# Matrix product with RMS normalisation of each row, scaled by gamma

A Trainium2 kernel in Tile, and a series of changes to it. Each change is traced through the code, then its result is given.

The kernel multiplies two 2048 by 2048 matrices on TensorE in sixteen row blocks, divides each row by its root mean square and multiplies by gamma. Blocks 0 to 3 are streamed with `a` and `b` in BF16; blocks 2 and 3 in the right half and all later pairs use seven Strassen products in place of eight. Later blocks are loaded by GpSimd DMAs into two `a32` slots, scaled per row by a power of two into FP16, transposed into `at_even` or `at_odd`, and multiplied while hooks between products prepare the next pair. ScalarE squares the results into `msq`, VectorE combines the products and scales most of the rows, and the Sync queue stores them, except one quarter of the last block, which the ScalarE queue stores. The framework orders every read and write of a tile in the order of the code and makes a new tile's first write wait for the last access to the earlier tile in its slot.

## The reference

~~~python
import numpy as np
def setup_inputs():
    m, k, n = 2048, 2048, 2048
    return {
        "a": np.random.randn(m, k).astype(np.float32),
        "b": np.random.randn(k, n).astype(np.float32),
        "gamma": np.random.randn(n).astype(np.float32),
        "eps": np.float32(1e-5),
    }
def reference(a: np.ndarray, b: np.ndarray, gamma: np.ndarray, eps: np.float32) -> np.ndarray:
    x = np.matmul(a, b)
    rms = np.sqrt(np.mean(x ** 2, axis=-1, keepdims=True) + eps)
    return (gamma * x / rms).astype(np.float32)
import numpy as _np_drawn
_drawn = setup_inputs
def setup_inputs():
    _np_drawn.random.seed(86419146)
    return _drawn()
~~~

## The kernel

This version passes the check below.

~~~python
from contextlib import ExitStack
import concourse.bass as bass
import concourse.tile as tile
from concourse import bass_utils, mybir
from concourse._compat import with_exitstack
from concourse.masks import make_identity
FP32 = mybir.dt.float32
BF16 = mybir.dt.bfloat16
FP16 = mybir.dt.float16
I32 = mybir.dt.int32
ACTF = mybir.ActivationFunctionType
ALU = mybir.AluOpType
@with_exitstack
def kernel_body(
    ctx: ExitStack,
    tc: tile.TileContext,
    a: bass.AP,
    b: bass.AP,
    gamma: bass.AP,
    eps: float,
    out: bass.AP,
):
    nc = tc.nc
    P = 128
    M, K = a.shape
    _, N = b.shape
    KT = K // P
    KP = KT // 2
    W2 = 2 * P
    MB = M // P
    CH = 512
    NCH = N // CH
    HALF = N // 2
    HB = 4
    NG = MB // 2
    G0 = HB // 2
    ctx.enter_context(tc.manual_schedule())
    consts = ctx.enter_context(tc.tile_pool(name="consts", bufs=1))
    a_pool = ctx.enter_context(tc.tile_pool(name="a_pool", bufs=2))
    sq_pool = ctx.enter_context(tc.tile_pool(name="sq_pool", bufs=1))
    stat_pool = ctx.enter_context(tc.tile_pool(name="stat_pool", bufs=4))
    msq_pool = ctx.enter_context(tc.tile_pool(name="msq_pool", bufs=8))
    ps_t = ctx.enter_context(tc.tile_pool(name="ps_t", bufs=1, space=bass.MemoryType.PSUM))
    ps_a = ctx.enter_context(tc.tile_pool(name="ps_a", bufs=7, space=bass.MemoryType.PSUM))
    inv_sqrt_n = 1.0 / float(N) ** 0.5
    early = consts.tile([P, 6 * 2048], BF16, name="early")
    head_at = consts.tile([P, KT, HB, P], BF16, name="head_at")
    raw = [[consts.tile([P, 2, HALF], BF16, name=f"b_{j}_{kp}") for kp in range(KP)]
           for j in range(2)]
    t_left = consts.tile([P, 3, KP, CH], BF16, name="t_left")
    t_right = early.rearrange("p (s k n) -> p s k n", s=3, k=KP)
    sums = [t_left, t_right]
    a0f = early[:, 0:2048].bitcast(FP32).rearrange("p (r k) -> p r k", r=HB)
    b0f = [early[:, 2048 + t * 2048:2048 + (t + 1) * 2048].bitcast(FP32) for t in range(2)]
    NAH = 6
    ah_slot = [early[:, 6144 + s * 1024:6144 + (s + 1) * 1024].rearrange("p (r k) -> p r k", r=HB)
               for s in range(NAH)]
    at_even = consts.tile([P, 2, KT, P], FP16, name="at_even")
    at_odd = (head_at.rearrange("p t r m -> p (t r m)").bitcast(FP16)
              [:, 0:2 * K].rearrange("p (b t m) -> p b t m", b=2, t=KT))
    x_slot = [consts.tile([P, HALF], FP32, name=f"x_{n}") for n in range(8)]
    spare = head_at.rearrange("p t r m -> p (t r m)")[:, K:2 * K].bitcast(FP32)
    spare = [spare[:, 0:CH], consts.tile([P, CH], FP32, name="t_first")]
    def a16_slot(mb):
        flat = head_at.rearrange("p t r m -> p (t r m)").bitcast(FP16)
        return flat[:, (2 + mb % 2) * K:(3 + mb % 2) * K]
    s_sum = {s: consts.tile([P, KP, P], FP16, name=f"s_{s}") for s in (1, 2, 5, 6, 7)}
    def at(mb):
        return (at_even, at_odd)[(mb // 2) % 2][:, mb % 2]
    nc.sync.dma_start(out=a0f, in_=a[0:HB * P, 0:W2].rearrange("(r p) k -> p r k", p=P))
    for t in range(2):
        nc.scalar.dma_start(out=b0f[t], in_=b[t * P:(t + 1) * P, 0:HALF])
    def ah(kp):
        return ah_slot[(kp - 1) % NAH]
    def load_b(j, kp):
        nc.gpsimd.dma_start(
            out=raw[j][kp],
            in_=b[kp * W2:(kp + 1) * W2, j * HALF:(j + 1) * HALF].rearrange(
                "(t p) n -> p t n", p=P))
    def load_head(kp):
        nc.gpsimd.dma_start(
            out=ah(kp),
            in_=a[0:HB * P, kp * W2:(kp + 1) * W2].rearrange("(r p) k -> p r k", p=P))
        load_b(0, kp)
    a32 = {}
    def load_half(mb, h):
        if h == 0:
            a32[mb] = a_pool.tile([P, K], FP32, name="a32")
        nc.gpsimd.dma_start(out=a32[mb][:, h * HALF:(h + 1) * HALF],
                            in_=a[mb * P:(mb + 1) * P, h * HALF:(h + 1) * HALF])
    def load_block(mb):
        a32[mb] = a_pool.tile([P, K], FP32, name="a32")
        nc.gpsimd.dma_start(out=a32[mb], in_=a[mb * P:(mb + 1) * P, :])
    pace = consts.tile([P, 1], FP32, name="pace")
    def wait_for(src):
        nc.gpsimd.tensor_copy(out=pace, in_=src)
    load_head(1)
    identity_f = t_left[:, 2, KP - 1, 0:2 * P].bitcast(FP32)
    make_identity(nc, identity_f)
    for kp in range(2, 4):
        load_head(kp)
    warm = sq_pool.tile([P, 2 * CH], BF16, name="sq")
    nc.vector.memset(warm, 0.0)
    nc.vector.memset(pace, 1.0)
    nc.scalar.activation(out=pace, in_=pace, func=ACTF.Sqrt)
    identity = consts.tile([P, P], BF16, name="identity")
    nc.vector.tensor_copy(out=identity, in_=identity_f)
    identity_h = consts.tile([P, P], FP16, name="identity_h")
    nc.vector.tensor_copy(out=identity_h, in_=identity_f)
    warm_bank = ps_a.tile([P, CH], FP32, name="acc")
    for _ in range(11):
        nc.tensor.matmul(warm_bank, warm[:, 0:P], warm[:, 0:CH], start=True, stop=True)
    gamma_sb = consts.tile([P, N], FP32, name="gamma_sb")
    def transpose_first():
        bank = [ps_t.tile([P, CH], FP32, name="tbank"), ps_a.tile([P, CH], FP32, name="acc")]
        view = [b.rearrange("p (r m) -> p r m", r=HB) for b in bank]
        for t in range(2):
            for r in range(HB):
                nc.tensor.matmul(view[t][:, r, :], a0f[:, r, t * P:(t + 1) * P], identity_f,
                                 is_transpose=True, start=(r == 0), stop=(r == HB - 1))
        for t in range(2):
            cast_first = [lambda: nc.vector.tensor_copy(out=raw[0][0][:, t, :CH],
                                                        in_=b0f[t][:, :CH]),
                          lambda: nc.scalar.copy(out=raw[0][0][:, t, CH:], in_=b0f[t][:, CH:])]
            move = [lambda h=h: nc.vector.tensor_copy(
                out=head_at[:, t, 2 * h:2 * h + 2, :], in_=view[t][:, 2 * h:2 * h + 2, :])
                for h in range(2)]
            for work in (cast_first + move if t == 0 else move + cast_first):
                work()
    def transpose_head(kp):
        bank = ps_t.tile([P, CH], FP32, name="tbank")
        view = bank.bitcast(BF16).rearrange("p (t r m) -> p t r m", t=2, r=HB)
        for t in range(2):
            for r in range(HB):
                nc.tensor.matmul(
                    view[:, t, r, :], ah(kp)[:, r, t * P:(t + 1) * P], identity,
                    is_transpose=True,
                    start=(t == 0 and r == 0), stop=(t == 1 and r == HB - 1),
                )
        nc.vector.tensor_copy(out=head_at[:, 2 * kp:2 * kp + 2, :, :], in_=view)
    a16 = {}
    def transpose_half(mb, g, own_bank):
        if own_bank:
            bank = ps_t.tile([P, CH], FP32, name="tbank")
        else:
            bank = ps_a.tile([P, CH], FP32, name="acc")
        view = bank.bitcast(FP16).rearrange("p (g m) -> p g m", m=P)
        for n in range(8):
            kt = g * 8 + n
            nc.tensor.matmul(
                view[:, n, :], a16[mb][:, kt * P:(kt + 1) * P], identity_h,
                is_transpose=True, start=(n == 0), stop=(n == 7),
            )
        return view
    def take_transposed(mb, g, view, copy):
        copy(out=at(mb)[:, g * 8:(g + 1) * 8, :], in_=view)
    def transpose_dma(mb):
        nc.sync.dma_start_transpose(at(mb), a16[mb])
    msq = {}
    n_sq = {}
    def new_msq(mb):
        msq[mb] = msq_pool.tile([P, NCH + 1], FP32, name="msq")
        n_sq[mb] = 0
    for mb in range(HB):
        new_msq(mb)
        nc.gpsimd.memset(msq[mb][:, NCH - 1:NCH], 0.0)
        nc.gpsimd.memset(msq[mb][:, NCH:], float(eps))
    norm = {}
    factor = {}
    def row_norm(mb):
        n2 = stat_pool.tile([P, 2], FP32, name="n2")
        for h in range(2):
            junk = sq_pool.tile([P, 2 * CH], BF16, name="sq")
            nc.scalar.activation(out=junk, in_=a32[mb][:, h * HALF:(h + 1) * HALF],
                                 func=ACTF.Square, scale=2.0 ** -8, accum_out=n2[:, h:h + 1])
        norm[mb] = stat_pool.tile([P, 1], FP32, name="norm")
        nc.scalar.activation(out=norm[mb], in_=n2[:, 0:1], func=ACTF.Sqrt, bias=n2[:, 1:2],
                             scale=1.0)
    def row_factor(mb):
        s = stat_pool.tile([P, 1], FP32, name="s")
        nc.vector.tensor_scalar_max(out=s, in0=norm.pop(mb), scalar1=1e-18)
        nc.vector.reciprocal(out=s, in_=s)
        nc.vector.tensor_single_scalar(out=s.bitcast(I32), in_=s.bitcast(I32),
                                       scalar=0x7F800000, op=ALU.bitwise_and)
        new_msq(mb)
        nc.vector.tensor_scalar(out=msq[mb][:, NCH:], in0=s, scalar1=s, scalar2=float(eps),
                                op0=ALU.mult, op1=ALU.mult)
        factor[mb] = s
    def row_apply(mb):
        a16[mb] = a16_slot(mb)
        if mb < HB + 2:
            nc.vector.tensor_scalar_mul(out=a16[mb], in0=a32.pop(mb), scalar1=factor.pop(mb))
        else:
            nc.scalar.activation(out=a16[mb], in_=a32.pop(mb), func=ACTF.Copy,
                                 scale=factor.pop(mb))
    def quarter(g, r, c):
        if g < G0:
            return head_at[:, c::2, 2 * g + r, :]
        return at(2 * g + r)[:, c::2, :]
    def sum_of(g, s):
        return s_sum[s].bitcast(BF16) if g < G0 else s_sum[s]
    def a_sums(g, which, lo=0, hi=KP):
        a11, a12, a21, a22 = (quarter(g, r, c) for r in range(2) for c in range(2))
        terms = {1: (a11, a22, ALU.add), 2: (a21, a22, ALU.add), 5: (a11, a12, ALU.add),
                 6: (a21, a11, ALU.subtract), 7: (a12, a22, ALU.subtract)}
        for s in which:
            x, y, op = terms[s]
            nc.vector.tensor_tensor(out=sum_of(g, s)[:, lo:hi, :], in0=x[:, lo:hi, :],
                                    in1=y[:, lo:hi, :], op=op)
    def b_quarter(j, kp, r, c):
        return raw[j][kp][:, r, c * CH:(c + 1) * CH]
    def b_sums(j, kp):
        b11, b12, b21, b22 = (b_quarter(j, kp, r, c) for r in range(2) for c in range(2))
        for n, (x, y, op) in enumerate(((b11, b22, ALU.add), (b12, b22, ALU.subtract),
                                        (b21, b11, ALU.subtract))):
            nc.vector.tensor_tensor(out=sums[j][:, n, kp, :], in0=x, in1=y, op=op)
    def b_sums_in_place(j, kp):
        flat = raw[j][kp].rearrange("p t n -> p (t n)").rearrange("p (q n) -> p q n", q=4)
        nc.vector.tensor_tensor(out=flat[:, 1:3, :], in0=flat[:, 1:3, :], in1=flat[:, 0::3, :],
                                op=ALU.add)
    def product_matmul(g, j, m, bank, kp, start=True):
        lhsT = {3: quarter(g, 0, 0), 4: quarter(g, 1, 1)}[m] if m in (3, 4) else sum_of(g, m)
        rhs = {1: lambda: sums[j][:, 0, kp, :], 2: lambda: b_quarter(j, kp, 0, 0),
               3: lambda: sums[j][:, 1, kp, :], 4: lambda: sums[j][:, 2, kp, :],
               5: lambda: b_quarter(j, kp, 1, 1), 6: lambda: b_quarter(j, kp, 0, 1),
               7: lambda: b_quarter(j, kp, 1, 0)}[m]()
        nc.tensor.matmul(bank, lhsT[:, kp, :], rhs,
                         start=(start and kp == 0), stop=(kp == KP - 1),
                         skip_group_check=not start)
    def product(g, j, m, bank, start=True, within={}):
        for kp in range(KP):
            for work in within.get(kp, ()):
                work()
            product_matmul(g, j, m, bank, kp, start)
    x_half = {}
    n_x = [0]
    def square(mb, src):
        c = n_sq[mb]
        n_sq[mb] += 1
        sq = sq_pool.tile([P, 2 * CH], BF16, name="sq")
        nc.scalar.activation(out=sq[:, 0:CH], in_=src, func=ACTF.Square,
                             scale=inv_sqrt_n, accum_out=msq[mb][:, c:c + 1])
    def square_half(mb, h):
        c = n_sq[mb]
        n_sq[mb] += 1
        sq = sq_pool.tile([P, 2 * CH], BF16, name="sq")
        nc.scalar.activation(out=sq, in_=x_tile(mb, h), func=ACTF.Square,
                             scale=inv_sqrt_n, accum_out=msq[mb][:, c:c + 1])
    def x_tile(mb, h):
        if (mb, h) not in x_half:
            n = n_x[0]
            n_x[0] += 1
            if n < 8:
                slot = n
            else:
                g = n // 4
                slot = ((0, 4, 1, 5), (0, 1, 4, 5))[g // 2 % 2 == 0][n % 4] + 2 * (g % 2)
            x_half[mb, h] = x_slot[slot]
        return x_half[mb, h]
    def x_chunk(mb, c):
        return x_tile(mb, c // 2)[:, (c % 2) * CH:(c % 2 + 1) * CH]
    rms_of = {}
    def take_rms(mb):
        tot = stat_pool.tile([P, 1], FP32, name="tot")
        nc.vector.reduce_sum(out=tot, in_=msq.pop(mb), axis=mybir.AxisListType.X)
        rms_of[mb] = stat_pool.tile([P, 1], FP32, name="rms")
        nc.scalar.activation(out=rms_of[mb], in_=tot, func=ACTF.Sqrt)
    def inverse(rms):
        r = stat_pool.tile([P, 1], FP32, name="r")
        nc.vector.reciprocal(out=r, in_=rms)
        return r
    def inverse_rms(last, partial):
        rms = stat_pool.tile([P, 1], FP32, name="rms")
        nc.scalar.activation(out=rms, in_=last, func=ACTF.Sqrt, bias=partial, scale=1.0)
        return inverse(rms)
    def rows(mb, lo, hi):
        return out[mb * P:(mb + 1) * P, lo:hi]
    inverse_of = {}
    def scale(mb, order=(0, 1)):
        if mb not in inverse_of:
            if mb not in rms_of:
                take_rms(mb)
            inverse_of[mb] = inverse(rms_of.pop(mb))
        for h in order:
            x = x_half[mb, h]
            nc.vector.scalar_tensor_tensor(
                out=x, in0=x, scalar=inverse_of[mb], in1=gamma_sb[:, h * HALF:(h + 1) * HALF],
                op0=ALU.mult, op1=ALU.mult)
    def store(mb, order=(0, 1)):
        for h in order:
            nc.sync.dma_start(out=rows(mb, h * HALF, (h + 1) * HALF), in_=x_half.pop((mb, h)))
    def finish(mb, order=(0, 1)):
        for h in order:
            scale(mb, (h,))
            store(mb, (h,))
    def head_rhs(c, kt):
        return raw[c // 2][kt // 2][:, kt % 2, (c % 2) * CH:(c % 2 + 1) * CH]
    def head_matmul(bank, r, c, kt):
        nc.tensor.matmul(bank, head_at[:, kt, r, :], head_rhs(c, kt),
                         start=(kt == 0), stop=(kt == KT - 1))
    def new_bank():
        return ps_a.tile([P, CH], FP32, name="acc")
    later = [("b", kp) for kp in range(KP)] + [("a", n) for n in range(4)]
    def load_later(n):
        for _ in range(min(n, len(later))):
            kind, which = later.pop(0)
            load_b(1, which) if kind == "b" else load_half(HB + which // 2, which % 2)
    def stream(groups, kp, before=(), when=None):
        order = [(g, kt) for kt in (2 * kp, 2 * kp + 1) for g in groups]
        if kp == KP - 1 or (kp == 0 and not before):
            order.sort(key=lambda x: groups.index(x[0]))
        for n, (g, kt) in enumerate(order):
            if n == (when or len(groups)):
                for work in before:
                    work()
            if kt == 0:
                banks[g] = new_bank()
            head_matmul(banks[g], *g, kt)
    def stream_in_parts(g, kp):
        part = ps_t.tile([P, CH], FP32, name="tbank")
        for t in range(2):
            nc.tensor.matmul(part, head_at[:, 2 * kp + t, g[0], :], head_rhs(g[1], 2 * kp + t),
                             start=(t == 0), stop=(t == 1))
        x = x_chunk(*g)
        if kp == 0:
            nc.scalar.copy(out=x, in_=part)
        else:
            nc.vector.tensor_tensor(out=x, in0=part, in1=x, op=ALU.add)
    def evict(groups, on_vector):
        for n, g in enumerate(groups):
            copy = nc.vector.tensor_copy if n in on_vector else nc.scalar.copy
            copy(out=x_chunk(*g), in_=banks[g])
    PAIR = G0 - 1
    groups1 = [(r, c) for r in range(HB) for c in range(2)][:-1]
    last1 = (HB - 1, 1)
    banks = {}
    for r in range(HB):
        x_tile(r, 0)
    early_sums = {4: ((2,), 0, 6), 5: ((5,), 0, 7), 6: ((1,), 0, KP)}
    transpose_first()
    for kp in range(KP):
        if kp + 4 < KP:
            load_head(kp + 4)
        else:
            load_later(1)
        before = [lambda: transpose_head(kp + 1)] if kp + 1 < KP else []
        if kp in early_sums:
            before.append(lambda: a_sums(PAIR, *early_sums[kp]))
        stream(groups1, kp, before, len(groups1) + 5 if kp == 0 else None)
        if kp == KP - 1:
            evict(groups1, (1, 3, 5))
        stream_in_parts(last1, kp)
        if kp > 0:
            b_sums(0, kp - 1)
        if 0 < kp < KP - 2:
            b_sums_in_place(0, kp - 1)
    load_later(2)
    squares = groups1 + [last1]
    plain = [(r, c) for r in range(2) for c in (2, 3)]
    pair = {}
    def pair_matmul(m, kp):
        if kp == 0:
            pair[m] = new_bank()
        product_matmul(PAIR, 1, m, pair[m], kp)
    def stream_right(kp):
        order = [(g, kt) for kt in (2 * kp, 2 * kp + 1) for g in plain]
        if kp in (0, KP - 1):
            order.sort(key=lambda x: plain.index(x[0]))
        if kp == KP - 1:
            for m in (2, 5):
                pair_matmul(m, kp)
            pair_matmul(1, kp - 1)
        for g, kt in order:
            if kt == 0:
                banks[g] = new_bank()
            head_matmul(banks[g], *g, kt)
        if kp < KP - 1:
            for m in (2, 5):
                pair_matmul(m, kp)
            if kp > 0:
                pair_matmul(1, kp - 1)
        else:
            pair_matmul(1, kp)
    for kp in range(KP):
        load_later(1)
        b_sums(1, kp)
        stream_right(kp)
        square(squares[kp][0], x_chunk(*squares[kp]))
        if kp > 0:
            b_sums_in_place(1, kp - 1)
        if kp == 0:
            b_sums(0, KP - 1)
            b_sums_in_place(0, KP - 3)
        if kp == 1:
            b_sums_in_place(0, KP - 2)
            b_sums_in_place(0, KP - 1)
        if kp == 2:
            a_sums(PAIR, (2,), 6, KP)
            a_sums(PAIR, (5,), 7, KP)
        if kp in (3, 4):
            a_sums(PAIR, ((7, 6)[kp - 3],))
    nc.gpsimd.dma_start(out=gamma_sb, in_=gamma.partition_broadcast(P))
    load_block(HB + 2)
    load_block(HB + 3)
    r2, r3 = HB - 2, HB - 1
    for r in range(HB):
        x_tile(r, 1)
    x11, x12, x21, x22 = (x_chunk(r, c) for r in (r2, r3) for c in (2, 3))
    nc.scalar.copy(out=x22, in_=pair[2])
    nc.vector.tensor_tensor(out=x22, in0=pair[5], in1=x22, op=ALU.add)
    evict(plain, (2, 3))
    b_sums_in_place(1, KP - 1)
    product(PAIR, 1, 4, pair[2], start=False)
    row_norm(HB)
    row_norm(HB + 1)
    nc.vector.tensor_tensor(out=x22, in0=pair[1], in1=x22, op=ALU.subtract)
    row_factor(HB)
    product(PAIR, 1, 3, pair[5], start=False)
    row_apply(HB)
    nc.scalar.copy(out=x21, in_=pair[2])
    row_factor(HB + 1)
    row_apply(HB + 1)
    p7 = new_bank()
    turned = {}
    def turn(mb, g):
        turned[mb, g] = transpose_half(mb, g, g == 0)
    product(PAIR, 1, 7, p7, within={5: [lambda: turn(HB, 0)]})
    turn(HB, 1)
    for g in range(2):
        take_transposed(HB, g, turned[HB, g], nc.scalar.copy)
    nc.scalar.copy(out=x12, in_=pair[5])
    p6 = new_bank()
    product(PAIR, 1, 6, p6)
    a_sums(G0, (5,))
    for g in range(2):
        turn(HB + 1, g)
        take_transposed(HB + 1, g, turned[HB + 1, g], nc.vector.tensor_copy)
    square_half(0, 1)
    square_half(1, 1)
    take_rms(0)
    a_sums(G0, (2, 1))
    def pair_sums():
        nc.vector.tensor_tensor(out=x11, in0=x22, in1=x21, op=ALU.add)
        nc.vector.tensor_tensor(out=x22, in0=x22, in1=x12, op=ALU.add)
    def pair_ends():
        nc.vector.tensor_tensor(out=x11, in0=p7, in1=x11, op=ALU.add)
        nc.vector.tensor_tensor(out=x22, in0=p6, in1=x22, op=ALU.add)
    late = []
    def last_squares():
        while late:
            square(*late.pop(0))
    def group_half(g, j, hooks):
        ra, rb = 2 * g, 2 * g + 1
        c1, c2 = 2 * j, 2 * j + 1
        def at_hook(n):
            for work in hooks.get(n, ()):
                work()
        x11, x12, x21, x22 = (x_chunk(ra, c1), x_chunk(ra, c2), x_chunk(rb, c1), x_chunk(rb, c2))
        first = (g, j) == (G0, 0)
        c, t = spare if first else (x22, x22)
        at_hook(0)
        p2, p5 = new_bank(), new_bank()
        one, two = ((5, p5), (2, p2)) if first else ((2, p2), (5, p5))
        product(g, j, *one)
        nc.scalar.copy(out=c, in_=one[1])
        last_squares()
        at_hook(1)
        product(g, j, *two)
        nc.vector.tensor_tensor(out=t, in0=two[1], in1=c, op=ALU.add)
        at_hook(2)
        p1 = new_bank()
        product(g, j, 1, p1)
        nc.vector.tensor_tensor(out=t, in0=p1, in1=t, op=ALU.subtract)
        at_hook(3)
        product(g, j, 4, p2, start=False)
        nc.scalar.copy(out=x21, in_=p2)
        square(rb, x21)
        nc.vector.tensor_tensor(out=x11, in0=t, in1=x21, op=ALU.add)
        at_hook(4)
        product(g, j, 3, p5, start=False)
        nc.scalar.copy(out=x12, in_=p5)
        square(ra, x12)
        nc.vector.tensor_tensor(out=t, in0=t, in1=x12, op=ALU.add)
        at_hook(5)
        p7 = new_bank()
        product(g, j, 7, p7)
        nc.vector.tensor_tensor(out=x11, in0=p7, in1=x11, op=ALU.add)
        late.append((ra, x11))
        at_hook(6)
        p6 = new_bank()
        product(g, j, 6, p6)
        nc.vector.tensor_tensor(out=x22, in0=p6, in1=t, op=ALU.add)
        late.append((rb, x22))
        at_hook(7)
    def load_after(g, mb):
        wait_for(at(2 * g + 3)[:, KT - 1, 0:1] if g == G0 else x_chunk(2 * g + 1, 1)[:, 0:1])
        load_block(mb)
    def hooks_of(g, j):
        hooks = {n: [] for n in range(8)}
        nxt = 2 * g + 2
        def hook(n, work, *args):
            hooks[n].append(lambda: work(*args))
        def apply(mb):
            row_apply(mb)
            transpose_dma(mb)
        more = g + 1 < NG
        if j == 0:
            if g == G0:
                hook(0, finish, 0, (1,))
                hook(1, row_norm, nxt)
                hook(1, take_rms, 1)
                hook(2, row_factor, nxt)
                hook(2, finish, 0, (0,))
                hook(2, apply, nxt)
                hook(2, row_norm, nxt + 1)
                hook(2, a_sums, g, (7, 6))
                hook(2, finish, 1, (1, 0))
                hook(2, row_factor, nxt + 1)
                hook(2, pair_sums)
                hook(2, pair_ends)
                hook(4, apply, nxt + 1)
                hook(7, square_half, r2, 1)
            else:
                done = [2 * g - 2, 2 * g - 1]
                if g == G0 + 1:
                    done.insert(0, r3)
                else:
                    hook(1, row_norm, nxt)
                for mb in done:
                    hook(1, take_rms, mb)
                hook(2, row_factor, nxt)
                hook(2, apply, nxt)
                if g == G0 + 1:
                    hook(2, finish, r3)
                hook(2, row_norm, nxt + 1)
                hook(3, scale, 2 * g - 2)
                hook(3, row_factor, nxt + 1)
                hook(4, apply, nxt + 1)
                hook(4, store, 2 * g - 2)
        else:
            if g == G0:
                hook(1, take_rms, r2)
                hook(1, square_half, r3, 1)
                hook(2, finish, r2, (1, 0))
            else:
                hook(2, finish, 2 * g - 1)
            if more:
                hook(3, a_sums, g + 1, (2, 5, 1))
                hook(6, a_sums, g + 1, (7,))
                hook(7, a_sums, g + 1, (6,))
            if g + 2 < NG:
                hook(0, load_after, g, nxt + 2)
                if g == G0:
                    hook(2, wait_for, x_slot[HB + r2][:, 0:1])
                    hook(2, load_block, nxt + 3)
                    hook(5, row_norm, nxt + 2)
                else:
                    hook(0, load_block, nxt + 3)
        return hooks
    def last_group():
        g = NG - 1
        ra, rb = 2 * g, 2 * g + 1
        x11, x12, x21, x22 = ([x_chunk(mb, 2 * j + c) for j in range(2)]
                              for mb in (ra, rb) for c in range(2))
        xa, xb = x_tile(ra, 0), x_tile(rb, 0)
        gam = [gamma_sb[:, c * CH:(c + 1) * CH] for c in range(NCH)]
        gam_left = gamma_sb[:, 0:HALF]
        t = x22
        def partial(mb):
            m = msq[mb]
            part = stat_pool.tile([P, 1], FP32, name="part")
            nc.vector.tensor_scalar(out=part, in0=m[:, 0:1], scalar1=m[:, 1:2],
                                    scalar2=m[:, NCH:], op0=ALU.add, op1=ALU.add)
            return part
        def plus(part, mb, c):
            both = stat_pool.tile([P, 1], FP32, name="both")
            nc.vector.tensor_tensor(out=both, in0=part, in1=msq[mb][:, c:c + 1], op=ALU.add)
            return both
        def add(out, in0, in1, op=ALU.add):
            nc.vector.tensor_tensor(out=out, in0=in0, in1=in1, op=op)
        def scaled_gamma(x, src, r, gamma_of_x):
            nc.vector.scalar_tensor_tensor(out=x, in0=src, scalar=r, in1=gamma_of_x,
                                           op0=ALU.mult, op1=ALU.mult)
        def by_r(x, r):
            nc.scalar.activation(out=x, in_=x, func=ACTF.Copy, scale=r)
        p4 = []
        for j in range(2):
            p5, p1 = new_bank(), new_bank()
            p4.append(new_bank())
            product(g, j, 5, p5)
            nc.scalar.copy(out=t[j], in_=p5)
            last_squares()
            product(g, j, 1, p1)
            add(t[j], p1, t[j], ALU.subtract)
            if j == 0:
                finish(2 * g - 2)
            product(g, j, 4, p4[j])
            nc.scalar.copy(out=x21[j], in_=p4[j])
            add(x11[j], t[j], x21[j])
            if j == 0:
                finish(2 * g - 1)
            product(g, j, 3, p5, start=False)
            nc.scalar.copy(out=x12[j], in_=p5)
            square(ra, x12[j])
            add(t[j], x11[j], x12[j])
            p7 = new_bank()
            product(g, j, 7, p7)
            add(x11[j], p7, x11[j])
            square(ra, x11[j])
            if j == 0:
                product(g, j, 2, p4[j], start=False)
                nc.scalar.copy(out=x21[j], in_=p4[j])
                square(rb, x21[j])
                add(t[j], t[j], x21[j], ALU.subtract)
                pre_a = partial(ra)
                add(xa, xa, gam_left, ALU.mult)
                add(x21[j], x21[j], gam[0], ALU.mult)
        r_a = inverse_rms(msq[ra][:, NCH - 1:NCH], plus(pre_a, ra, 2))
        by_r(xa, r_a)
        nc.sync.dma_start(out=rows(ra, 0, HALF), in_=xa)
        p6 = new_bank()
        product(g, 0, 6, p6)
        add(x22[0], p6, t[0])
        square(rb, x22[0])
        nc.gpsimd.tensor_tensor(out=x22[0], in0=x22[0], in1=gam[1], op=ALU.mult)
        scaled_gamma(x_tile(ra, 1), x_tile(ra, 1), r_a, gamma_sb[:, HALF:])
        nc.sync.dma_start(out=rows(ra, HALF, N), in_=x_tile(ra, 1))
        product(g, 1, 2, p4[1], start=False)
        add(t[1], t[1], p4[1], ALU.subtract)
        square(rb, p4[1])
        pre_b = partial(rb)
        right = a_pool.tile([P, K], FP32, name="a32")[:, 0:HALF]
        half_sq = stat_pool.tile([P, 2], FP32, name="n2")
        halves = [slice(0, CH // 2), slice(CH // 2, CH)]
        p6 = [new_bank()[:, 0:CH // 2] for _ in halves]
        for bank, col in zip(p6, halves):
            for kp in range(KP):
                nc.tensor.matmul(bank, s_sum[6][:, kp, :], b_quarter(1, kp, 0, 1)[:, col],
                                 start=(kp == 0), stop=(kp == KP - 1))
        for h, col in enumerate(halves):
            add(x22[1][:, col], p6[h], t[1][:, col])
            nc.gpsimd.tensor_tensor(out=right[:, CH:][:, col], in0=x22[1][:, col],
                                    in1=gam[3][:, col], op=ALU.mult)
            sq = sq_pool.tile([P, 2 * CH], BF16, name="sq")
            nc.scalar.activation(out=sq[:, 0:CH // 2], in_=x22[1][:, col], func=ACTF.Square,
                                 scale=inv_sqrt_n, accum_out=half_sq[:, h:h + 1])
        part = stat_pool.tile([P, 1], FP32, name="part")
        nc.vector.tensor_scalar(out=part, in0=half_sq[:, 0:1], scalar1=pre_b,
                                scalar2=msq[rb][:, 2:3], op0=ALU.add, op1=ALU.add)
        add(right[:, 0:CH], p4[1], gam[2], ALU.mult)
        r_b = inverse_rms(half_sq[:, 1:2], part)
        by_r(right[:, 0:CH], r_b)
        nc.vector.tensor_scalar_mul(out=xb[:, 0:CH], in0=xb[:, 0:CH], scalar1=r_b)
        nc.sync.dma_start(out=rows(rb, 0, CH), in_=xb[:, 0:CH])
        nc.vector.tensor_scalar_mul(out=right[:, CH:], in0=right[:, CH:], scalar1=r_b)
        nc.sync.dma_start(out=rows(rb, HALF, N), in_=right)
        nc.vector.tensor_scalar_mul(out=xb[:, CH:], in0=xb[:, CH:], scalar1=r_b)
        nc.scalar.dma_start(out=rows(rb, CH, HALF), in_=xb[:, CH:])
    for g in range(G0, NG - 1):
        for j in range(2):
            group_half(g, j, hooks_of(g, j))
    last_group()
_INS = ['a', 'b', 'gamma', 'eps']
_OUTS = [((2048, 2048), 'float32')]
_NUMBERS = {'eps': 9.999999747378752e-06}
def kernel(**inputs):
    import numpy as _np
    import concourse.bacc as _bacc
    import concourse.tile as _tile
    from concourse import mybir as _mybir
    from concourse.bass_utils import run_bass_kernel_spmd as _run
    nc = _bacc.Bacc("TRN2", target_bir_lowering=False, num_devices=1)
    arrays, args = {}, []
    for name in _INS:
        if name in _NUMBERS:
            args.append(_NUMBERS[name])
            continue
        a = _np.ascontiguousarray(inputs[name])
        if a.dtype.kind in "iu":
            a = a.astype(_np.int64)
        arrays[f"in_{name}_dram"] = a
        args.append(nc.dram_tensor(f"in_{name}_dram", a.shape, _mybir.dt.from_np(a.dtype), kind="ExternalInput").ap())
    for i, (shape, dtype) in enumerate(_OUTS):
        dt = _mybir.dt.from_np(_np.dtype(dtype))
        args.append(nc.dram_tensor(f"out_{i}_dram", shape, dt, kind="ExternalOutput").ap())
    with _tile.TileContext(nc) as tc:
        kernel_body(tc, *args)
    r = _run(nc, [arrays], core_ids=[0])
    got = tuple(r.results[0][f"out_{i}_dram"] for i in range(len(_OUTS)))
    return got[0]
~~~

## The check

Each version is built for the chip and then run in the instruction-level simulator with its race detector on. The run must end, and the outputs must be finite and agree with the reference within bounds. A version can fail by a data race (a PSUM bank conflict among them), a semaphore race, a deadlock, NaN or inf, wrong values, a read of memory that it has not written, or a refusal by the build. The simulator fills memory that was never written with NaN and refuses most reads of bytes that still belong to an earlier tile. Tile gives a tile its slot at its first write; tiles of one tag take their slots in the order in which the code first writes them, while other ready work may be reordered; a deadlock over slots is found when the kernel is built.

## Change 1, to the kernel above

~~~diff
--- before.py
+++ after.py
@@ -549,13 +549,9 @@
                 hook(6, a_sums, g + 1, (7,))
                 hook(7, a_sums, g + 1, (6,))
             if g + 2 < NG:
-                hook(0, load_after, g, nxt + 2)
-                if g == G0:
-                    hook(2, wait_for, x_slot[HB + r2][:, 0:1])
-                    hook(2, load_block, nxt + 3)
-                    hook(5, row_norm, nxt + 2)
-                else:
-                    hook(0, load_block, nxt + 3)
+                hook(2 if g == G0 else 0, load_after, g, nxt + 2)
+                hook(2 if g == G0 else 0, load_block, nxt + 3)
+                hook(5, row_norm, nxt + 2)
         return hooks
     def last_group():
         g = NG - 1
@@ -622,14 +618,12 @@
         product(g, 0, 6, p6)
         add(x22[0], p6, t[0])
         square(rb, x22[0])
-        nc.gpsimd.tensor_tensor(out=x22[0], in0=x22[0], in1=gam[1], op=ALU.mult)
         scaled_gamma(x_tile(ra, 1), x_tile(ra, 1), r_a, gamma_sb[:, HALF:])
         nc.sync.dma_start(out=rows(ra, HALF, N), in_=x_tile(ra, 1))
         product(g, 1, 2, p4[1], start=False)
         add(t[1], t[1], p4[1], ALU.subtract)
         square(rb, p4[1])
         pre_b = partial(rb)
-        right = a_pool.tile([P, K], FP32, name="a32")[:, 0:HALF]
         half_sq = stat_pool.tile([P, 2], FP32, name="n2")
         halves = [slice(0, CH // 2), slice(CH // 2, CH)]
         p6 = [new_bank()[:, 0:CH // 2] for _ in halves]
@@ -639,23 +633,23 @@
                                  start=(kp == 0), stop=(kp == KP - 1))
         for h, col in enumerate(halves):
             add(x22[1][:, col], p6[h], t[1][:, col])
-            nc.gpsimd.tensor_tensor(out=right[:, CH:][:, col], in0=x22[1][:, col],
-                                    in1=gam[3][:, col], op=ALU.mult)
             sq = sq_pool.tile([P, 2 * CH], BF16, name="sq")
             nc.scalar.activation(out=sq[:, 0:CH // 2], in_=x22[1][:, col], func=ACTF.Square,
                                  scale=inv_sqrt_n, accum_out=half_sq[:, h:h + 1])
         part = stat_pool.tile([P, 1], FP32, name="part")
         nc.vector.tensor_scalar(out=part, in0=half_sq[:, 0:1], scalar1=pre_b,
                                 scalar2=msq[rb][:, 2:3], op0=ALU.add, op1=ALU.add)
-        add(right[:, 0:CH], p4[1], gam[2], ALU.mult)
+        add(x22[0], x22[0], gam[1], ALU.mult)
         r_b = inverse_rms(half_sq[:, 1:2], part)
-        by_r(right[:, 0:CH], r_b)
-        nc.vector.tensor_scalar_mul(out=xb[:, 0:CH], in0=xb[:, 0:CH], scalar1=r_b)
-        nc.sync.dma_start(out=rows(rb, 0, CH), in_=xb[:, 0:CH])
-        nc.vector.tensor_scalar_mul(out=right[:, CH:], in0=right[:, CH:], scalar1=r_b)
-        nc.sync.dma_start(out=rows(rb, HALF, N), in_=right)
-        nc.vector.tensor_scalar_mul(out=xb[:, CH:], in0=xb[:, CH:], scalar1=r_b)
-        nc.scalar.dma_start(out=rows(rb, CH, HALF), in_=xb[:, CH:])
+        x = xb[:, 0:CH]
+        nc.vector.tensor_scalar_mul(out=x, in0=x, scalar1=r_b)
+        nc.sync.dma_start(out=rows(rb, 0, CH), in_=x)
+        x = xb[:, CH:]
+        by_r(x, r_b)
+        nc.scalar.dma_start(out=rows(rb, CH, HALF), in_=x)
+        for c, x, src in ((3, x22[1], x22[1]), (2, x21[1], p4[1])):
+            scaled_gamma(x, src, r_b, gam[c])
+            nc.sync.dma_start(out=rows(rb, c * CH, (c + 1) * CH), in_=x)
     for g in range(G0, NG - 1):
         for j in range(2):
             group_half(g, j, hooks_of(g, j))
~~~

The block loads of group `G0` move to hook 2, `row_norm(nxt + 2)` runs at hook 5 of more groups, and the end of `last_group` drops `right` and its GpSimd products. Two things are to be checked: whether each quarter of row block `rb` is squared before scaling and stored with gamma and `r_b` applied once, and whether a repeated `row_norm` leaves `norm` and the stat slots valid.

`x21[0]` is squared, multiplied by `gam[0]` at `j` = 0, and scaled by `r_b` at the end. `x22[0]` is squared by `square(rb, x22[0])`, multiplied once by `add(x22[0], x22[0], gam[1], ALU.mult)` and scaled by `by_r`. `p4[1]` and both halves of `x22[1]` are squared unscaled; `scaled_gamma` then applies `r_b` with `gam[2]` and `gam[3]`. The four stores cover columns 0 to 2047 once. The root takes `msq[rb]` columns 0, 1, 2, the eps column and both columns of `half_sq`.

`row_norm` runs at hook 5 for `g` 2 to 5, on blocks 8, 10, 12 and 14; groups 4, 5 and 6 repeat it at hook 1 on 10, 12 and 14. `a32` still holds each block, since `row_apply` comes at hook 2. The second call binds `norm[mb]` to a new tile with the same value, which `row_factor` pops. The first tile has only its writer, so its slot among four is released. Blocks 8 and 9 load after `row_apply(6)` and `row_apply(7)`, traced a half earlier.

Verdict: it passes the check.

Result: the version passed the check.

## Change 2, to the kernel above

~~~diff
--- before.py
+++ after.py
@@ -51,7 +51,6 @@
     t_right = early.rearrange("p (s k n) -> p s k n", s=3, k=KP)
     sums = [t_left, t_right]
     a0f = early[:, 0:2048].bitcast(FP32).rearrange("p (r k) -> p r k", r=HB)
-    b0f = [early[:, 2048 + t * 2048:2048 + (t + 1) * 2048].bitcast(FP32) for t in range(2)]
     NAH = 6
     ah_slot = [early[:, 6144 + s * 1024:6144 + (s + 1) * 1024].rearrange("p (r k) -> p r k", r=HB)
                for s in range(NAH)]
@@ -67,16 +66,16 @@
     s_sum = {s: consts.tile([P, KP, P], FP16, name=f"s_{s}") for s in (1, 2, 5, 6, 7)}
     def at(mb):
         return (at_even, at_odd)[(mb // 2) % 2][:, mb % 2]
-    nc.sync.dma_start(out=a0f, in_=a[0:HB * P, 0:W2].rearrange("(r p) k -> p r k", p=P))
-    for t in range(2):
-        nc.scalar.dma_start(out=b0f[t], in_=b[t * P:(t + 1) * P, 0:HALF])
+    for h, queue in enumerate((nc.sync, nc.scalar)):
+        queue.dma_start(out=a0f[:, 2 * h:2 * h + 2, :],
+                        in_=a[2 * h * P:(2 * h + 2) * P, 0:W2].rearrange("(r p) k -> p r k", p=P))
     def ah(kp):
         return ah_slot[(kp - 1) % NAH]
     def load_b(j, kp):
-        nc.gpsimd.dma_start(
-            out=raw[j][kp],
-            in_=b[kp * W2:(kp + 1) * W2, j * HALF:(j + 1) * HALF].rearrange(
-                "(t p) n -> p t n", p=P))
+        for t in range(2):
+            lo = kp * W2 + t * P
+            nc.gpsimd.dma_start(out=raw[j][kp][:, t, :],
+                                in_=b[lo:lo + P, j * HALF:(j + 1) * HALF])
     def load_head(kp):
         nc.gpsimd.dma_start(
             out=ah(kp),
@@ -94,9 +93,10 @@
     pace = consts.tile([P, 1], FP32, name="pace")
     def wait_for(src):
         nc.gpsimd.tensor_copy(out=pace, in_=src)
-    load_head(1)
+    load_b(0, 0)
     identity_f = t_left[:, 2, KP - 1, 0:2 * P].bitcast(FP32)
     make_identity(nc, identity_f)
+    load_head(1)
     for kp in range(2, 4):
         load_head(kp)
     warm = sq_pool.tile([P, 2 * CH], BF16, name="sq")
@@ -108,7 +108,7 @@
     identity_h = consts.tile([P, P], FP16, name="identity_h")
     nc.vector.tensor_copy(out=identity_h, in_=identity_f)
     warm_bank = ps_a.tile([P, CH], FP32, name="acc")
-    for _ in range(11):
+    for _ in range(8):
         nc.tensor.matmul(warm_bank, warm[:, 0:P], warm[:, 0:CH], start=True, stop=True)
     gamma_sb = consts.tile([P, N], FP32, name="gamma_sb")
     def transpose_first():
@@ -118,15 +118,9 @@
             for r in range(HB):
                 nc.tensor.matmul(view[t][:, r, :], a0f[:, r, t * P:(t + 1) * P], identity_f,
                                  is_transpose=True, start=(r == 0), stop=(r == HB - 1))
-        for t in range(2):
-            cast_first = [lambda: nc.vector.tensor_copy(out=raw[0][0][:, t, :CH],
-                                                        in_=b0f[t][:, :CH]),
-                          lambda: nc.scalar.copy(out=raw[0][0][:, t, CH:], in_=b0f[t][:, CH:])]
-            move = [lambda h=h: nc.vector.tensor_copy(
-                out=head_at[:, t, 2 * h:2 * h + 2, :], in_=view[t][:, 2 * h:2 * h + 2, :])
-                for h in range(2)]
-            for work in (cast_first + move if t == 0 else move + cast_first):
-                work()
+        for t, copy in enumerate((nc.vector.tensor_copy, nc.scalar.copy)):
+            for h in range(2):
+                copy(out=head_at[:, t, 2 * h:2 * h + 2, :], in_=view[t][:, 2 * h:2 * h + 2, :])
     def transpose_head(kp):
         bank = ps_t.tile([P, CH], FP32, name="tbank")
         view = bank.bitcast(BF16).rearrange("p (t r m) -> p t r m", t=2, r=HB)
@@ -346,7 +340,7 @@
         before = [lambda: transpose_head(kp + 1)] if kp + 1 < KP else []
         if kp in early_sums:
             before.append(lambda: a_sums(PAIR, *early_sums[kp]))
-        stream(groups1, kp, before, len(groups1) + 5 if kp == 0 else None)
+        stream(groups1, kp, before, len(groups1) + 3)
         if kp == KP - 1:
             evict(groups1, (1, 3, 5))
         stream_in_parts(last1, kp)
@@ -363,24 +357,24 @@
             pair[m] = new_bank()
         product_matmul(PAIR, 1, m, pair[m], kp)
     def stream_right(kp):
-        order = [(g, kt) for kt in (2 * kp, 2 * kp + 1) for g in plain]
-        if kp in (0, KP - 1):
-            order.sort(key=lambda x: plain.index(x[0]))
+        def plain_matmuls(order):
+            for g, kt in order:
+                if kt == 0:
+                    banks[g] = new_bank()
+                head_matmul(banks[g], *g, kt)
+        first, second = ([(g, 2 * kp + t) for g in plain] for t in range(2))
+        if kp == 0:
+            plain_matmuls(x for both in zip(first, second) for x in both)
+            pair_matmul(2, kp)
+            pair_matmul(5, kp)
+            return
         if kp == KP - 1:
-            for m in (2, 5):
-                pair_matmul(m, kp)
             pair_matmul(1, kp - 1)
-        for g, kt in order:
-            if kt == 0:
-                banks[g] = new_bank()
-            head_matmul(banks[g], *g, kt)
-        if kp < KP - 1:
-            for m in (2, 5):
-                pair_matmul(m, kp)
-            if kp > 0:
-                pair_matmul(1, kp - 1)
-        else:
-            pair_matmul(1, kp)
+        plain_matmuls(first)
+        pair_matmul(2, kp)
+        plain_matmuls(second)
+        pair_matmul(5, kp)
+        pair_matmul(1, kp if kp == KP - 1 else kp - 1)
     for kp in range(KP):
         load_later(1)
         b_sums(1, kp)
@@ -408,15 +402,16 @@
     x11, x12, x21, x22 = (x_chunk(r, c) for r in (r2, r3) for c in (2, 3))
     nc.scalar.copy(out=x22, in_=pair[2])
     nc.vector.tensor_tensor(out=x22, in0=pair[5], in1=x22, op=ALU.add)
-    evict(plain, (2, 3))
+    evict(plain[:3], (0, 1, 2))
+    row_norm(HB)
+    row_norm(HB + 1)
+    evict(plain[3:], ())
+    row_factor(HB)
+    row_apply(HB)
     b_sums_in_place(1, KP - 1)
     product(PAIR, 1, 4, pair[2], start=False)
-    row_norm(HB)
-    row_norm(HB + 1)
     nc.vector.tensor_tensor(out=x22, in0=pair[1], in1=x22, op=ALU.subtract)
-    row_factor(HB)
     product(PAIR, 1, 3, pair[5], start=False)
-    row_apply(HB)
     nc.scalar.copy(out=x21, in_=pair[2])
     row_factor(HB + 1)
     row_apply(HB + 1)
~~~

The first `b` pair is loaded by casting DMAs, `a0f` arrives on two queues, `stream_right` is reordered, and `row_norm` and `row_apply(HB)` move ahead of the pair's products 4 and 3. Two things are to be checked: whether `pair[1]`, `pair[2]` and `pair[5]` accumulate every `kp` once, and whether `a16_slot(HB)` is written only after the last matmul that reads that part of `head_at`.

In the new `stream_right`, trip 0 runs pairs 2 and 5 at `kp` 0. Trips 1 to 6 run both at `kp` and pair 1 at `kp - 1`. Trip 7 runs pair 1 at 6 first and at 7 last. Each of the three banks receives `kp` 0 to 7 once.

`a16_slot(4)` is elements 4096 to 6143 of the flattened `head_at`. One `kt` fills `HB * P` = 512 elements, so the slot is `kt` 8 to 11 of all four row blocks. `row_apply(HB)` now precedes `product(PAIR, 1, 4, pair[2], start=False)` and `product(PAIR, 1, 3, pair[5], start=False)`. Product 4 reads `kt` 9 and 11 of row block 3 at `kp` 4 and 5; product 3 reads `kt` 8 and 10 of row block 2.

These matmuls are ordered after the write, so nothing races: they take the FP16 bits of block 4 as BF16 weights. `x21` and `x12` receive the spoiled sums, and `pair_sums` carries them into `x11` and `x22`. Row blocks 2 and 3 are wrong in columns 1024 to 2047, and the root mean square of their rows is wrong with them.

Verdict: it gives wrong values.

Result: the version gave wrong values.

~~~text
output 0 (2048, 2048): relative error 4.946e-01 (under 2e-2 is asked for); farthest at (379, 1869): 16.7686767578125 for -4.760427474975586
~~~

## Change 3, on top of change 1

This one passes the check and is taken as given; a later change starts from it.

~~~diff
--- before.py
+++ after.py
@@ -493,7 +493,7 @@
         late.append((rb, x22))
         at_hook(7)
     def load_after(g, mb):
-        wait_for(at(2 * g + 3)[:, KT - 1, 0:1] if g == G0 else x_chunk(2 * g + 1, 1)[:, 0:1])
+        wait_for(x_slot[HB + r2][:, 0:1] if g == G0 else x_chunk(2 * g + 1, 1)[:, 0:1])
         load_block(mb)
     def hooks_of(g, j):
         hooks = {n: [] for n in range(8)}
@@ -522,20 +522,20 @@
                 hook(7, square_half, r2, 1)
             else:
                 done = [2 * g - 2, 2 * g - 1]
+                hook(0, row_factor, nxt)
+                hook(1, apply, nxt)
                 if g == G0 + 1:
+                    hook(2, finish, r3)
                     done.insert(0, r3)
-                else:
-                    hook(1, row_norm, nxt)
                 for mb in done:
                     hook(1, take_rms, mb)
-                hook(2, row_factor, nxt)
-                hook(2, apply, nxt)
+                hook(1, row_norm, nxt + 1)
+                hook(2, row_factor, nxt + 1)
+                if g > G0 + 1:
+                    hook(3, scale, 2 * g - 2)
+                hook(4, apply, nxt + 1)
                 if g == G0 + 1:
-                    hook(2, finish, r3)
-                hook(2, row_norm, nxt + 1)
-                hook(3, scale, 2 * g - 2)
-                hook(3, row_factor, nxt + 1)
-                hook(4, apply, nxt + 1)
+                    hook(4, scale, 2 * g - 2)
                 hook(4, store, 2 * g - 2)
         else:
             if g == G0:
~~~

## Change 4, on top of change 3

~~~diff
--- before.py
+++ after.py
@@ -493,7 +493,7 @@
         late.append((rb, x22))
         at_hook(7)
     def load_after(g, mb):
-        wait_for(x_slot[HB + r2][:, 0:1] if g == G0 else x_chunk(2 * g + 1, 1)[:, 0:1])
+        wait_for(at(2 * g + 3)[:, KT - 1, 0:1] if g == G0 else x_chunk(2 * g + 1, 1)[:, 0:1])
         load_block(mb)
     def hooks_of(g, j):
         hooks = {n: [] for n in range(8)}
~~~

For `g == G0`, `load_after` again waits on the last tile of `at(2 * g + 3)` where it had waited on `x_slot[HB + r2]`. Two things are to be checked: whether the transposing DMA that writes `at(2 * g + 3)` can complete without anything queued behind the GpSimd copy, and whether `a32[nxt + 2]` lands in a released slot before `row_norm(nxt + 2)` reads it at hook 5.

`transpose_dma(7)` is traced at hook 4 of `group_half(2, 0)`. It needs `row_apply(7)` on ScalarE, traced directly before, and the earlier accesses to `at(7)`, which is `kt` 4 to 7 of `head_at` and contains `spare[0]`. Those are the head's writes and matmuls, the pair's sums and products and the uses of `c` in the first half, all traced before hook 4. Ahead of it on the Sync queue stand the stores of blocks 0 and 1 and the transpose of block 6. The copy into `pace` comes at hook 2 of `group_half(2, 1)`. Behind it on GpSimd are the loads of blocks 8 and 9, which feed only later code, so the wait closes no circle.

`a32` has two slots, and block 8 follows block 6, whose readers are `row_norm(6)` and `row_apply(6)` at hooks 1 and 2 of the half before. Block 9 follows block 7, read for the last time by `row_apply(7)` at hook 4. `row_norm(8)` at hook 5 reads the tile that the DMA of hook 2 writes, and waits for it.

Verdict: it passes the check.

Result: the version passed the check.

## Change 5, on top of change 1

~~~diff
--- before.py
+++ after.py
@@ -549,9 +549,13 @@
                 hook(6, a_sums, g + 1, (7,))
                 hook(7, a_sums, g + 1, (6,))
             if g + 2 < NG:
-                hook(2 if g == G0 else 0, load_after, g, nxt + 2)
-                hook(2 if g == G0 else 0, load_block, nxt + 3)
-                hook(5, row_norm, nxt + 2)
+                hook(0, load_after, g, nxt + 2)
+                if g == G0:
+                    hook(2, wait_for, x_slot[HB + r2][:, 0:1])
+                    hook(2, load_block, nxt + 3)
+                    hook(5, row_norm, nxt + 2)
+                else:
+                    hook(0, load_block, nxt + 3)
         return hooks
     def last_group():
         g = NG - 1
@@ -618,12 +622,14 @@
         product(g, 0, 6, p6)
         add(x22[0], p6, t[0])
         square(rb, x22[0])
+        nc.gpsimd.tensor_tensor(out=x22[0], in0=x22[0], in1=gam[1], op=ALU.mult)
         scaled_gamma(x_tile(ra, 1), x_tile(ra, 1), r_a, gamma_sb[:, HALF:])
         nc.sync.dma_start(out=rows(ra, HALF, N), in_=x_tile(ra, 1))
         product(g, 1, 2, p4[1], start=False)
         add(t[1], t[1], p4[1], ALU.subtract)
         square(rb, p4[1])
         pre_b = partial(rb)
+        right = a_pool.tile([P, K], FP32, name="a32")[:, 0:HALF]
         half_sq = stat_pool.tile([P, 2], FP32, name="n2")
         halves = [slice(0, CH // 2), slice(CH // 2, CH)]
         p6 = [new_bank()[:, 0:CH // 2] for _ in halves]
@@ -633,6 +639,8 @@
                                  start=(kp == 0), stop=(kp == KP - 1))
         for h, col in enumerate(halves):
             add(x22[1][:, col], p6[h], t[1][:, col])
+            nc.gpsimd.tensor_tensor(out=right[:, CH:][:, col], in0=x22[1][:, col],
+                                    in1=gam[3][:, col], op=ALU.mult)
             sq = sq_pool.tile([P, 2 * CH], BF16, name="sq")
             nc.scalar.activation(out=sq[:, 0:CH // 2], in_=x22[1][:, col], func=ACTF.Square,
                                  scale=inv_sqrt_n, accum_out=half_sq[:, h:h + 1])
~~~

The split `G0` load hooks return, and `last_group` regains the tile `right` and the GpSimd products by `gam[1]` and `gam[3]`, while its closing scale and store code stays. Two things are to be checked: whether `x22[0]` is multiplied by `gam[1]` exactly once before its store, and whether `right` obtains an `a_pool` slot whose earlier `a32` block has no reader left.

`add(x22[0], p6, t[0])` completes the quarter and `square(rb, x22[0])` reads it. The restored `nc.gpsimd.tensor_tensor(out=x22[0], in0=x22[0], in1=gam[1], op=ALU.mult)` then multiplies it by gamma. Further down, the version it starts from still holds `add(x22[0], x22[0], gam[1], ALU.mult)`, which multiplies the same tile again on VectorE. That instruction waits for the GpSimd one, so the two products follow each other without a race. `x22[0]` is `xb[:, CH:]`, which `by_r(x, r_b)` scales once and the ScalarE queue stores to `rows(rb, CH, HALF)`. Row block 15 therefore gets gamma squared in columns 512 to 1023. The square came before both products, so `r_b` is right and the other quarters are unharmed.

`right` is the `a32` tile after blocks 14 and 15 and follows block 14 in its slot. Block 14 was last read by `row_apply(14)` in `group_half(6, 0)`, so the slot is free. The closing stores take `x21[1]` and `x22[1]`, so the products in `right` reach no output. `gamma` is drawn at random, and its square differs from it.

Verdict: it gives wrong values.

Result: the version gave wrong values.

~~~text
output 0 (2048, 2048): relative error 2.301e-01 (under 2e-2 is asked for); farthest at (1973, 994): -26.36568260192871 for 9.785852432250977
~~~

## Change 6, to the kernel above

This one passes the check and is taken as given; a later change starts from it.

~~~diff
--- before.py
+++ after.py
@@ -51,7 +51,6 @@
     t_right = early.rearrange("p (s k n) -> p s k n", s=3, k=KP)
     sums = [t_left, t_right]
     a0f = early[:, 0:2048].bitcast(FP32).rearrange("p (r k) -> p r k", r=HB)
-    b0f = [early[:, 2048 + t * 2048:2048 + (t + 1) * 2048].bitcast(FP32) for t in range(2)]
     NAH = 6
     ah_slot = [early[:, 6144 + s * 1024:6144 + (s + 1) * 1024].rearrange("p (r k) -> p r k", r=HB)
                for s in range(NAH)]
@@ -67,16 +66,16 @@
     s_sum = {s: consts.tile([P, KP, P], FP16, name=f"s_{s}") for s in (1, 2, 5, 6, 7)}
     def at(mb):
         return (at_even, at_odd)[(mb // 2) % 2][:, mb % 2]
-    nc.sync.dma_start(out=a0f, in_=a[0:HB * P, 0:W2].rearrange("(r p) k -> p r k", p=P))
-    for t in range(2):
-        nc.scalar.dma_start(out=b0f[t], in_=b[t * P:(t + 1) * P, 0:HALF])
+    for h, queue in enumerate((nc.sync, nc.scalar)):
+        queue.dma_start(out=a0f[:, 2 * h:2 * h + 2, :],
+                        in_=a[2 * h * P:(2 * h + 2) * P, 0:W2].rearrange("(r p) k -> p r k", p=P))
     def ah(kp):
         return ah_slot[(kp - 1) % NAH]
     def load_b(j, kp):
-        nc.gpsimd.dma_start(
-            out=raw[j][kp],
-            in_=b[kp * W2:(kp + 1) * W2, j * HALF:(j + 1) * HALF].rearrange(
-                "(t p) n -> p t n", p=P))
+        for t in range(2):
+            lo = kp * W2 + t * P
+            nc.gpsimd.dma_start(out=raw[j][kp][:, t, :],
+                                in_=b[lo:lo + P, j * HALF:(j + 1) * HALF])
     def load_head(kp):
         nc.gpsimd.dma_start(
             out=ah(kp),
@@ -94,9 +93,10 @@
     pace = consts.tile([P, 1], FP32, name="pace")
     def wait_for(src):
         nc.gpsimd.tensor_copy(out=pace, in_=src)
-    load_head(1)
+    load_b(0, 0)
     identity_f = t_left[:, 2, KP - 1, 0:2 * P].bitcast(FP32)
     make_identity(nc, identity_f)
+    load_head(1)
     for kp in range(2, 4):
         load_head(kp)
     warm = sq_pool.tile([P, 2 * CH], BF16, name="sq")
@@ -108,7 +108,7 @@
     identity_h = consts.tile([P, P], FP16, name="identity_h")
     nc.vector.tensor_copy(out=identity_h, in_=identity_f)
     warm_bank = ps_a.tile([P, CH], FP32, name="acc")
-    for _ in range(11):
+    for _ in range(8):
         nc.tensor.matmul(warm_bank, warm[:, 0:P], warm[:, 0:CH], start=True, stop=True)
     gamma_sb = consts.tile([P, N], FP32, name="gamma_sb")
     def transpose_first():
@@ -118,15 +118,9 @@
             for r in range(HB):
                 nc.tensor.matmul(view[t][:, r, :], a0f[:, r, t * P:(t + 1) * P], identity_f,
                                  is_transpose=True, start=(r == 0), stop=(r == HB - 1))
-        for t in range(2):
-            cast_first = [lambda: nc.vector.tensor_copy(out=raw[0][0][:, t, :CH],
-                                                        in_=b0f[t][:, :CH]),
-                          lambda: nc.scalar.copy(out=raw[0][0][:, t, CH:], in_=b0f[t][:, CH:])]
-            move = [lambda h=h: nc.vector.tensor_copy(
-                out=head_at[:, t, 2 * h:2 * h + 2, :], in_=view[t][:, 2 * h:2 * h + 2, :])
-                for h in range(2)]
-            for work in (cast_first + move if t == 0 else move + cast_first):
-                work()
+        for t, copy in enumerate((nc.vector.tensor_copy, nc.scalar.copy)):
+            for h in range(2):
+                copy(out=head_at[:, t, 2 * h:2 * h + 2, :], in_=view[t][:, 2 * h:2 * h + 2, :])
     def transpose_head(kp):
         bank = ps_t.tile([P, CH], FP32, name="tbank")
         view = bank.bitcast(BF16).rearrange("p (t r m) -> p t r m", t=2, r=HB)
~~~

## Change 7, to the kernel above

~~~diff
--- before.py
+++ after.py
@@ -67,12 +67,24 @@
     s_sum = {s: consts.tile([P, KP, P], FP16, name=f"s_{s}") for s in (1, 2, 5, 6, 7)}
     def at(mb):
         return (at_even, at_odd)[(mb // 2) % 2][:, mb % 2]
+    def spread(rows_of_b):
+        return rows_of_b.rearrange("(v u) n -> u v n", u=P // 4)
+    def by_fours(tile_of_b):
+        return tile_of_b.rearrange("(u v) n -> u v n", v=4)
+    def spread_columns(cols):
+        return cols.rearrange("p (t v u) -> p t u v", v=4, u=P // 4)
     nc.sync.dma_start(out=a0f, in_=a[0:HB * P, 0:W2].rearrange("(r p) k -> p r k", p=P))
     for t in range(2):
-        nc.scalar.dma_start(out=b0f[t], in_=b[t * P:(t + 1) * P, 0:HALF])
+        nc.scalar.dma_start(out=by_fours(b0f[t]), in_=spread(b[t * P:(t + 1) * P, 0:HALF]))
     def ah(kp):
         return ah_slot[(kp - 1) % NAH]
     def load_b(j, kp):
+        if kp == 0:
+            for t in range(2):
+                nc.gpsimd.dma_start(
+                    out=by_fours(raw[j][0][:, t, :]),
+                    in_=spread(b[t * P:(t + 1) * P, j * HALF:(j + 1) * HALF]))
+            return
         nc.gpsimd.dma_start(
             out=raw[j][kp],
             in_=b[kp * W2:(kp + 1) * W2, j * HALF:(j + 1) * HALF].rearrange(
@@ -116,7 +128,8 @@
         view = [b.rearrange("p (r m) -> p r m", r=HB) for b in bank]
         for t in range(2):
             for r in range(HB):
-                nc.tensor.matmul(view[t][:, r, :], a0f[:, r, t * P:(t + 1) * P], identity_f,
+                nc.tensor.matmul(view[t][:, r, :],
+                                 spread_columns(a0f[:, r, t * P:(t + 1) * P])[:, 0], identity_f,
                                  is_transpose=True, start=(r == 0), stop=(r == HB - 1))
         for t in range(2):
             cast_first = [lambda: nc.vector.tensor_copy(out=raw[0][0][:, t, :CH],
@@ -188,11 +201,13 @@
         factor[mb] = s
     def row_apply(mb):
         a16[mb] = a16_slot(mb)
-        if mb < HB + 2:
-            nc.vector.tensor_scalar_mul(out=a16[mb], in0=a32.pop(mb), scalar1=factor.pop(mb))
-        else:
-            nc.scalar.activation(out=a16[mb], in_=a32.pop(mb), func=ACTF.Copy,
-                                 scale=factor.pop(mb))
+        x, s = a32.pop(mb), factor.pop(mb)
+        first = a16[mb][:, 0:W2].rearrange("p (t u v) -> p t u v", v=4, u=P // 4)
+        for dst, src in ((first, spread_columns(x[:, 0:W2])), (a16[mb][:, W2:], x[:, W2:])):
+            if mb < HB + 2:
+                nc.vector.tensor_scalar_mul(out=dst, in0=src, scalar1=s)
+            else:
+                nc.scalar.activation(out=dst, in_=src, func=ACTF.Copy, scale=s)
     def quarter(g, r, c):
         if g < G0:
             return head_at[:, c::2, 2 * g + r, :]
~~~

The first 256 rows of `b` are loaded in a permuted partition order, and the matching columns of `a` are permuted in `transpose_first` and `row_apply`. Two things are to be checked: whether `a` and `b` use the same order of the contraction index in every product, and whether a DMA destination viewed through `by_fours`, with partitions stepped in its second dimension, reaches the intended partitions.

`spread` puts row `32 * v + u` of a 128-row block at position (u, v), and `by_fours` names partition `4 * u + v` there. `spread_columns` moves column `32 * v + u` of `a` to that same position, in `transpose_first` and in `row_apply`. The two contraction orders agree for `kt` 0 and 1.

The second dimension of `by_fours` steps one whole partition. The Trainium skill (DMA: Bandwidth & Descriptors) states that such an SBUF-side pattern builds but takes its partition from dim 0 alone and applies the later step inside that row. This is a second fault.

`transpose_first` passes `spread_columns(a0f[:, r, t * P:(t + 1) * P])[:, 0]` as the stationary operand. After the partition dimension it holds 32 steps of 1 outside 4 steps of 32. The two merge only if the outer step is 4 × 32 = 128, and it is 1. A stationary operand is K partitions by one free dimension of M columns; this one has two. The matmul is refused while the kernel is built, before any DMA runs.

Verdict: the build refuses it.

Result: the version was refused by the build.

~~~text
AssertionError: matmul: the stationary operand (lhsT) lowers to [[6144, 128], [1, 32], [32, 4]], which must be a [K, M] pattern with exactly one free dimension (got 3 dims including the partition dim); slice or rearrange lhsT so its free dims merge (the compiler back end: "RHS AP can only have one free dimension")
  line 702, in kernel: kernel_body(tc, *args)
  line 355, in kernel_body: transpose_first()
  line 131, in transpose_first: nc.tensor.matmul(view[t][:, r, :],
~~~

## Change 8, on top of change 6

~~~diff
--- before.py
+++ after.py
@@ -357,24 +357,24 @@
             pair[m] = new_bank()
         product_matmul(PAIR, 1, m, pair[m], kp)
     def stream_right(kp):
-        order = [(g, kt) for kt in (2 * kp, 2 * kp + 1) for g in plain]
-        if kp in (0, KP - 1):
-            order.sort(key=lambda x: plain.index(x[0]))
+        def plain_matmuls(order):
+            for g, kt in order:
+                if kt == 0:
+                    banks[g] = new_bank()
+                head_matmul(banks[g], *g, kt)
+        first, second = ([(g, 2 * kp + t) for g in plain] for t in range(2))
+        if kp == 0:
+            plain_matmuls(x for both in zip(first, second) for x in both)
+            pair_matmul(2, kp)
+            pair_matmul(5, kp)
+            return
         if kp == KP - 1:
-            for m in (2, 5):
-                pair_matmul(m, kp)
             pair_matmul(1, kp - 1)
-        for g, kt in order:
-            if kt == 0:
-                banks[g] = new_bank()
-            head_matmul(banks[g], *g, kt)
-        if kp < KP - 1:
-            for m in (2, 5):
-                pair_matmul(m, kp)
-            if kp > 0:
-                pair_matmul(1, kp - 1)
-        else:
-            pair_matmul(1, kp)
+        plain_matmuls(first)
+        pair_matmul(2, kp)
+        plain_matmuls(second)
+        pair_matmul(5, kp)
+        pair_matmul(1, kp if kp == KP - 1 else kp - 1)
     for kp in range(KP):
         load_later(1)
         b_sums(1, kp)
@@ -543,13 +543,9 @@
                 hook(6, a_sums, g + 1, (7,))
                 hook(7, a_sums, g + 1, (6,))
             if g + 2 < NG:
-                hook(0, load_after, g, nxt + 2)
-                if g == G0:
-                    hook(2, wait_for, x_slot[HB + r2][:, 0:1])
-                    hook(2, load_block, nxt + 3)
-                    hook(5, row_norm, nxt + 2)
-                else:
-                    hook(0, load_block, nxt + 3)
+                hook(2 if g == G0 else 0, load_after, g, nxt + 2)
+                hook(2 if g == G0 else 0, load_block, nxt + 3)
+                hook(5, row_norm, nxt + 2)
         return hooks
     def last_group():
         g = NG - 1
~~~

`stream_right` interleaves its plain and pair matmuls in a new order, the `G0` block loads move to hook 2, and `row_norm(nxt + 2)` runs at hook 5 for every group that loads. Two things are to be checked: whether `pair[1]`, `pair[2]` and `pair[5]` each accumulate all `kp` within the seven `ps_a` banks, and whether repeating `row_norm` on a block leaves `norm` correct.

Trip 0 of `stream_right` runs pairs 2 and 5 at `kp` 0 and returns. Trips 1 to 6 run both at `kp` and pair 1 at `kp - 1`; trip 7 runs pair 1 at 6, the others at 7, and pair 1 at 7 last. Each pair gets `kp` 0 to 7 in order, with `start` only at 0. Trip 0 opens four `plain` banks and two pair banks and trip 1 opens the seventh, which equals `bufs=7`; the left half's banks were emptied by `evict(groups1, (1, 3, 5))`. A [128, 512] FP32 tile is one 2 KiB bank, so by the Trainium skill (PSUM — Partial Sum Buffer) a `start` clears no other pair.

`row_norm` runs at hook 5 on blocks 8, 10, 12 and 14 and again at hook 1 on 10, 12 and 14 in groups 4 to 6. `a32[mb]` keeps its slot until `row_apply` at hook 2, so both calls read the same bytes. `norm[mb]` is rebound to the second tile, which `row_factor` pops; the first has no reader and frees its slot.

Verdict: it passes the check.

Result: the version passed the check.

## Change 9, on top of change 8

~~~diff
--- before.py
+++ after.py
@@ -93,10 +93,9 @@
     pace = consts.tile([P, 1], FP32, name="pace")
     def wait_for(src):
         nc.gpsimd.tensor_copy(out=pace, in_=src)
-    load_b(0, 0)
+    load_head(1)
     identity_f = t_left[:, 2, KP - 1, 0:2 * P].bitcast(FP32)
     make_identity(nc, identity_f)
-    load_head(1)
     for kp in range(2, 4):
         load_head(kp)
     warm = sq_pool.tile([P, 2 * CH], BF16, name="sq")
@@ -543,9 +542,13 @@
                 hook(6, a_sums, g + 1, (7,))
                 hook(7, a_sums, g + 1, (6,))
             if g + 2 < NG:
-                hook(2 if g == G0 else 0, load_after, g, nxt + 2)
-                hook(2 if g == G0 else 0, load_block, nxt + 3)
-                hook(5, row_norm, nxt + 2)
+                hook(0, load_after, g, nxt + 2)
+                if g == G0:
+                    hook(2, wait_for, x_slot[HB + r2][:, 0:1])
+                    hook(2, load_block, nxt + 3)
+                    hook(5, row_norm, nxt + 2)
+                else:
+                    hook(0, load_block, nxt + 3)
         return hooks
     def last_group():
         g = NG - 1
~~~

The call `load_b(0, 0)` is removed, `load_head(1)` moves ahead of `make_identity`, and the block loads return to hook 0 with the separate `G0` wait. Two things are to be checked: whether `raw[0][0]` is written before `head_rhs` and `b_sums(0, 0)` read it, and whether each `load_block` fills its `a32` slot after the previous block's last reader.

`load_head(kp)` ends with `load_b(0, kp)`. Its calls are now `load_head(1)`, the loop over `range(2, 4)`, and `load_head(kp + 4)` for `kp` 0 to 3, so `raw[0][1]` to `raw[0][7]` are filled. `load_later` calls `load_b(1, which)`, which fills the right half. In the version it starts from, `transpose_first` moves only `view` into `head_at`. `b_sums_in_place(0, 0)` writes the middle quarters of `raw[0][0]`, in trip 1.

Trip 0 calls `stream` on `groups1`, and its first entry is group (0, 0) at `kt` 0. `head_rhs(0, 0)` is `raw[0][0][:, 0, 0:512]`, so this matmul reads a tile that no DMA has filled. `b_sums(0, 0)` in trip 1 reads the same tile later. A chip would multiply whatever bytes lie there.

The block loads at hook 0, and at hook 2 for block 9, follow `row_apply` of the block two before, traced in the first half of the same group. Their slots are sound, but the unwritten read comes first, in the head.

Verdict: it reads memory that it has not written, or goes out of bounds.

Result: the version read memory that it had not written, or went out of bounds.

~~~text
RuntimeError: Attempt to read data for sbuf tensor b_0_0_80 (id: 8) accessed memory that's uninitialized
~~~

## Change 10, to the kernel above

~~~diff
--- before.py
+++ after.py
@@ -549,13 +549,9 @@
                 hook(6, a_sums, g + 1, (7,))
                 hook(7, a_sums, g + 1, (6,))
             if g + 2 < NG:
-                hook(0, load_after, g, nxt + 2)
-                if g == G0:
-                    hook(2, wait_for, x_slot[HB + r2][:, 0:1])
-                    hook(2, load_block, nxt + 3)
-                    hook(5, row_norm, nxt + 2)
-                else:
-                    hook(0, load_block, nxt + 3)
+                hook(2 if g == G0 else 0, load_after, g, nxt + 2)
+                hook(2 if g == G0 else 0, load_block, nxt + 3)
+                hook(5, row_norm, nxt + 2)
         return hooks
     def last_group():
         g = NG - 1
~~~

Both block loads of group `G0` move to hook 2 behind one wait, and `row_norm(nxt + 2)` runs at hook 5 for every group that loads. Two things are to be checked: whether a second `row_norm` on the same block leaves `norm` and the `stat_pool` slots valid, and whether both `a32` slots are released and refilled before `row_norm` and `row_apply` read the new blocks.

`hook(5, row_norm, nxt + 2)` runs for `g` 2 to 5, on blocks 8, 10, 12 and 14. Group 3 has no `row_norm(nxt)` of its own; groups 4, 5 and 6 call it at hook 1 on 10, 12 and 14. Both calls read an `a32[mb]` that `row_apply` pops only at hook 2, so they compute one value. The second binds `norm[mb]` to a fresh tile, and `row_factor` pops that one. `norm` and `n2` have four slots each: an `n2` tile is read by its own `Sqrt`, and the unread first `norm` tile is released after its write, so no slot is held.

Block 8 follows block 6 and block 9 follows block 7 in the two `a32` slots. Blocks 6 and 7 are last read by `row_apply` at hooks 2 and 4 of `group_half(2, 0)`, and both DMAs are traced at hook 2 of `group_half(2, 1)`. `row_norm(8)` comes at hook 5 there; `row_apply(8)`, `row_norm(9)` and `row_apply(9)` come in `group_half(3, 0)`. Each waits for its DMA.

Verdict: it passes the check.

Result: the version passed the check.
